# A change to a kernel

A Trainium2 kernel in raw Bass. Each change is traced through the code before it is run; then its result is given, and at the end why.

## The inputs

From the reference program:

~~~python
D_MODEL = 1024
BATCH = 1
SEQ = 1024
DEPTH = 1
CTX_LEN = 256
GRID_W = 64
D_MIX = D_MODEL
W_A = D_MIX // 4
W_B = D_MIX // 4
W_C = D_MIX // 4
W_D = D_MIX - W_A - W_B - W_C
MLSTM_HEADS = 4
MLSTM_HD = W_A // MLSTM_HEADS
MLSTM_CHUNK = 64
SGU_GROUPS = 4
SGU_GD = W_B // SGU_GROUPS
SGU_CHUNK = 128
CONV_WIDTH = 31
CONV_PAD = CONV_WIDTH // 2
S5_P = 16
S5_GROUPS = W_D // S5_P
S5_N = 64
D_FF = -(-8 * D_MODEL // (3 * 256)) * 256
ALPHA = (2 * DEPTH) ** 0.25
BETA = (8 * DEPTH) ** -0.25
LN_EPS = 1e-5
OFF_B = 4 * W_A + 4 * MLSTM_HEADS
OFF_C = OFF_B + 2 * W_B
OFF_D = OFF_C + 2 * W_C
P_IN = OFF_D + W_D
_first_inputs = first_inputs
_narrow_inputs = first_inputs
EPS = 1e-6
CONV_WIDTH_2 = 4
MIX_WIDTH = 2 * D_MODEL
ATT_HEAD_DIM = 64
ATT_WIDTH = MIX_WIDTH // 4
ATT_HEADS = ATT_WIDTH // ATT_HEAD_DIM
Q_BLOCK = 128
SSD_HEAD_DIM = 64
SSD_WIDTH = MIX_WIDTH // 2
SSD_HEADS = SSD_WIDTH // SSD_HEAD_DIM
SSD_GROUPS = 2
SSD_STATE = 128
SSD_CHUNK = 128
DT_MIN = 0.001
def setup_inputs(seed=0):
    out = dict(first_inputs(seed))
    for name, value in second_inputs(seed + 1).items():
        if name != "x":
            out[name + "_2"] = value
    return out
def setup_inputs(seed=0):
    import zlib
    import numpy as np
    out = dict(_drawn_inputs(seed))
    spreads = {}
    factors = {'s5_glu_b': 8.0,
     'norm_g_2': 6.458,
     'q_norm_g_2': 8.0,
     'k_norm_g_2': 8.0,
     'forget_b_2': 8.0,
     'ssd_conv_b_2': 64.0,
     'ssd_dt_bias_2': 2.919,
     'ssd_d_2': 200.0,
     'ssd_norm_g_2': 47.361,
     'lru_conv_b_2': 8.0,
     'lru_w_a_2': 6.585,
     'lru_b_a_2': 200.0,
     'lru_w_x_2': 3.319,
     'lru_b_x_2': 64.0}
    for name, (base, spread) in spreads.items():
        noise = np.random.default_rng([zlib.crc32(name.encode()), seed]).standard_normal(out[name].shape)
        drawn = base * np.exp(spread * noise) if base else spread * noise
        out[name] = jnp.asarray(drawn.astype(out[name].dtype))
    for name, factor in factors.items():
        out[name] = (out[name] * factor).astype(out[name].dtype)
    return out
~~~

## The kernel

This version passes the check below. Parts that the changes do not touch are left out, as marked.

~~~python
import math
from contextlib import ExitStack, contextmanager
import concourse.bass as bass
from concourse import mybir
P = 128
F32 = mybir.dt.float32
ALU = mybir.AluOpType
ACT = mybir.ActivationFunctionType
AX = mybir.AxisListType.X
PSB = 512
D = 1024
KT = D // P
T = 1024
NT = T // P
HALF = 512
# ... lines 16 to 34 left out
EPS = 1e-6
ATT_W, ATT_H, ATT_HD = 512, 8, 64
SSD_W, SSD_H, SSD_P, SSD_G, SSD_N, SSD_C = 1024, 16, 64, 2, 128, 128
# ... lines 38 to 60 left out
    def view(self, at, *shape, parts=P):
        n = math.prod(shape)
        assert at + n <= self.size, (at, shape)
        if at < X0:
            assert at + n <= X0
            v = self.t[0:parts, at:at + n]
        else:
            v = self.work[0:parts, at - X0:at - X0 + n]
        if len(shape) == 2:
            v = v.rearrange("p (a b) -> p a b", b=shape[1])
        elif len(shape) == 3:
            v = v.rearrange("p (a b c) -> p a b c", b=shape[1], c=shape[2])
        return v
# ... lines 74 to 94 left out
M_WX = M_SC2 + 8
M_SMALL = M_WX + 32
# ... lines 97 to 160 left out
def rounded(nc, S, name, at, *shape):
    return nc.alloc_sbuf_tensor_at(name, [P, *shape], FR, offset=S.base + 4 * at)
def psum(nc, ctx, name, *shape):
    return ctx.enter_context(nc.psum_tensor(name, [P, *shape], F32))
def col(S, name, i=0, n=1, parts=slice(0, P)):
    at, _ = COL[name]
# ... lines 167 to 169 left out
def stage_constants(nc, I, S):
    with memory(S) as ctx:
        s = semaphores(nc, S, ctx, "c", "memset masks rows x0 x1 cin turned x_out h_out cols silu dve")
        m = semaphores(nc, S, ctx, "ca", "w0 w1 w2 w3 w4 w5 w6 w7 done rowc rowd turned zero pick")
        A = S.arena
# ... lines 175 to 198 left out
        with block_of(nc, S) as block:
# ... lines 200 to 218 left out
            def _(act):
                n = 0
                for p, pack in enumerate(PACKS):
                    at = 0
                    for name, k in pack:
# ... lines 224 to 228 left out
                        else:
                            flat = {1: "a -> a", 2: "a b -> (a b)", 3: "a b c -> (a b c)"}[len(a.shape)]
# ... lines 231 to 237 left out
                for j in range(3):
                    part = slice(32 * j, 32 * j + 2)
                    nc.scalar.activation(pick[part, :], S.ident[part, part], ACT.Copy).then_inc(m.pick, 1)
# ... lines 241 to 257 left out
            def _(pool):
                pool.memset(S.ident, 0.0).then_inc(s.memset, 1)
                for t in (S.ones, S.t_le, S.t_ge, S.t_lt, S.t_gt):
                    pool.memset(t, 1.0).then_inc(s.memset, 1)
                pool.memset(S.mean, 1.0 / D).then_inc(s.memset, 1)
# ... lines 263 to 270 left out
            def _(pe):
# ... lines 272 to 300 left out
                for p, pack in enumerate(PACKS):
                    k = sum(n for _, n in pack)
                    pe.transpose(ps[:, p, 0:k], rows[0:k, p, :], S.ident[0:k, 0:k]).then_inc(s.turned, 1)
# ... lines 304 to 320 left out
            def _(dve):
# ... lines 322 to 349 left out
                nc.vector.tensor_tensor(S.mod[:, 0:n, :], pt[:, 0:2 * n].rearrange("p (a b) -> p a b", b=2),
                                        S.cols[:, at:at + n].unsqueeze(2).broadcast_to([P, n, 2]), ALU.add).then_inc(s.dve, 1)
# ... lines 352 to 373 left out
def stage_mlstm(nc, I, S):
    A = S.arena
# ... lines 376 to 382 left out
    W = A.view(z, 4, 4 * P)
# ... lines 384 to 402 left out
    with memory(S) as ctx:
        s = semaphores(nc, S, ctx, "ml", "kt ktc vs st stc rows dd m0 m1 scores w ahead states intra inter scaled sum dve"
# ... lines 405 to 408 left out
        with block_of(nc, S) as block:
            @block.tensor
            def _(pe):
# ... lines 412 to 421 left out
                def out(i):
                    if i == 0:
                        pe.wait_ge(s.states, NT - 1)
                        pe.wait_ge(s.ahead, NT - 1)
                        pe.wait_ge(s.stc, NT + 1)
                    else:
                        pe.wait_ge(s.scaled, i)
                    for a in range(2):
                        for e in range(2):
                            mm = pe.matmul(pE[:, e, a * 2 * V1:(a + 1) * 2 * V1], S.z[part[e], a, i * P:(i + 1) * P],
                                           CS[part[e], i, a, :, :].rearrange("p d v -> p (d v)"), start=True, stop=True)
                    mm.then_inc(s.inter, 1)
                    if i:
                        pe.wait_ge(s.sum, i)
                    for d in range(2):
                        pe.wait_ge(s.w, 2 * i + d + 1)
                        for h in range(HEADS):
                            a, e = h // 2, h % 2
                            mm = pe.matmul(pI[:, e, (2 * a + d) * V1:(2 * a + d + 1) * V1],
                                           W[:, 2 * (i % 2) + d, (2 * e + a) * P:(2 * e + a + 1) * P],
                                           S.vt[:, i * HEADS + h, :], start=True, stop=True)
                    mm.then_inc(s.intra, 1)
# ... lines 444 to 467 left out
                mm.then_inc(s.st, 1)
                pe.wait_ge(s.ktc, 4)
                for i in range(NT):
# ... lines 471 to 479 left out
                    mm.then_inc(s.st, 1)
# ... lines 481 to 497 left out
            def _(pool):
                for n, i in enumerate(order):
                    if n >= 2:
                        pool.wait_ge(s.st, n - 1)
# ... lines 502 to 514 left out
            def _(act):
                def state(i):
                    act.wait_ge(s.st, i + 2)
                    nc.scalar.activation(PS[:, i, :, :, :].rearrange("p a d v -> p (a d v)"),
                                         pE[:, (i + 1) % 2, 0:4 * V1], ACT.Copy).then_inc(s.stc, 1)
                act.wait_ge(s.st, 1)
# ... lines 521 to 544 left out
                def root(r):
                    act.wait_ge(s.var, r + 1)
                    nc.scalar.activation(rs[:, r, :], rs[:, r, :], ACT.Sqrt).then_inc(s.root, 1)
# ... lines 548 to 554 left out
            def _(dve):
# ... lines 556 to 606 left out
                def norm(r):
                    dve.wait_ge(s.root, r + 1)
                    step(nc.vector.reciprocal(rs[:, r, :], rs[:, r, :]))
                    nc.vector.tensor_tensor(heads(r), heads(r), rs[:, r, :].unsqueeze(2).broadcast_to([P, 8, HD]), ALU.mult)\
                        .then_inc(s.normed, 1)
# ... lines 612 to 657 left out
def s5_views(S):
    A = S.arena
    V = Views()
    DT = 2 * KT
    NS = S5CC + S5C
    V.N_CA = 2 * DT * 9 * S5P
    V.CA0 = X0
    V.ca = [A.view(X0 + i * DT * 9 * S5P, DT, 9 * S5P) for i in range(2)]
    z = KC0 + DT * 9 * S5P
    V.pw = [A.view(z + i * DT * 9, 9, DT) for i in range(2)]
    z += 2 * DT * 9
    V.bb = [A.view(z + i * DT * S5P, DT, S5P) for i in range(2)]
    z += 2 * DT * S5P
    V.p = [A.view(z + i * DT, DT) for i in range(9)] + [A.view(WR0 + 10368 + i * DT, DT) for i in range(15)]
    assert z + 9 * DT <= SV0
    V.wv = [A.view(Z0 + i * 2048, DT, S5L * S5P) for i in range(2)]
    V.T = [A.view(SV0, S5G, P), A.view(X0 + V.N_CA, S5G, P)]
    V.Kb = A.view(U50, S5G, P)
    V.K = A.view(U5C0, S5G, P)
    V.wvT = [A.view(SV0 + i * 2048, DT, P) for i in range(2)]
    V.tab = [A.view(X0 + i * DT * NS, DT, NS) for i in range(2)]
    V.UT = A.view(X0 + 2 * DT * NS, S5G, S5C + 2 * S5CC)
    V.Uj = A.view(U50, 2, S5L * (S5C + 2 * S5CC)).rearrange("p m (j c) -> p m j c", j=S5L)
    V.st = [A.view(SV0 + i * DT * NS, DT, NS) for i in range(2)]
    V.ca_back = Z0 + 6 * T
    V.w_back = WR0 + 4 * T
    V.wv0 = A.view(V.w_back + 2176, 2, KT * P)
    V.Km = A.view(V.w_back + 2176 + 2048, S5G, P)
    V.yc = A.view(V.w_back + 2176, S5L, W_MIX)
    V.ys = A.view(V.w_back, 2, T)
    return V
def stage_front(nc, I, S):
    V = s5_views(S)
    A = S.arena
    DT, NS = 2 * KT, S5CC + S5C
# ... lines 693 to 726 left out
    at = SV0
# ... lines 728 to 745 left out
    st, mv, var = A.view(z, NT, 6), A.view(z + 48, NT, 2), A.view(z + 64, NT)
# ... lines 747 to 763 left out
    with memory(S) as ctx:
        s = semaphores(nc, S, ctx, "fr", "w0 w1 w2 w3 wt wd wk ws rows done free kept u ut h_d h_a wv0")
# ... lines 766 to 779 left out
        with block_of(nc, S) as block:
            @block.sync
            def _(sp):
# ... lines 783 to 795 left out
                sp.dma_start(S.kept[0], A.view(X0, TILE8)).then_inc(s.kept, 16)
# ... lines 797 to 835 left out
            def _(pe):
# ... lines 837 to 975 left out
                pe.transpose(pt[:, 64:64 + S5G], drow.rearrange("g j p -> g (j p)"),
                             S.ident[0:S5G, 0:S5G]).then_inc(p.turned, 1)
# ... lines 978 to 1014 left out
            def _(act):
# ... lines 1016 to 1038 left out
                for n, (_, _, rows, cols, kind, i) in enumerate(jobs):
# ... lines 1040 to 1064 left out
                    if n == 12:
                        for h in range(2):
                            act.wait_ge(c.root, h + 1)
                            nc.scalar.activation(rs[:, cut[h]], rs[:, cut[h]], ACT.Sqrt).then_inc(c.inverse, 1)
                    if n == 14:
                        act.wait_ge(g.root, 1)
                        nc.scalar.activation(var, var, ACT.Sqrt).then_inc(g.root, 1)
# ... lines 1072 to 1094 left out
            def _(dve):
# ... lines 1096 to 1124 left out
                def input_output_weights():
# ... lines 1126 to 1145 left out
                    dve.wait_ge(s.kept, 16)
# ... lines 1147 to 1384 left out
def stage_s5(nc, I, S):
    V = s5_views(S)
    A = S.arena
    DT = 2 * KT
    NS = S5CC + S5C
# ... lines 1390 to 1397 left out
    st = A.view(SV0, 2, DT, NS)
# ... lines 1399 to 1410 left out
    with memory(S) as ctx:
# ... lines 1412 to 1417 left out
        with block_of(nc, S) as block:
# ... lines 1419 to 1521 left out
            def _(act):
                act.wait_ge(m.zero, 3)
                for j in range(3):
                    part = slice(32 * j, 32 * j + 2)
                    nc.scalar.activation(pick[part, :], S.ident[part, part], ACT.Copy).then_inc(m.pick, 1)
# ... lines 1527 to 1555 left out
            def _(dve):
                done = 0
                for n in range(0, DT, 2):
                    way = slice(None) if n < KT else slice(None, None, -1)
                    tre = [tr[:, n + i, :][:, way].unsqueeze(1).broadcast_to([P, 2, NS]) for i in range(2)]
                    tim = [ti[:, n + i, :][:, way].unsqueeze(1).broadcast_to([P, 2, NS]) for i in range(2)]
# ... lines 1562 to 1581 left out
                    for i in range(2):
                        dve.wait_ge(s.dve, done + 2 + i + 1)
                        nc.vector.tensor_tensor(w[i], g[i], tim[i], ALU.mult)
                        nc.vector.tensor_tensor(st[:, :, n + i, :], g[i], tre[i], ALU.mult).then_inc(s.dve, 1)
                    for i in range(2):
                        dve.wait_ge(s.dve, done + 4 + i + 1)
                        nc.vector.tensor_tensor(st[:, 0, n + i, :], st[:, 0, n + i, :], w[i][:, 1, :], ALU.add)
                        c = nc.vector.tensor_tensor(st[:, 1, n + i, :], st[:, 1, n + i, :], w[i][:, 0, :], ALU.subtract)
# ... lines 1590 to 1611 left out
                chain(nc.vector.tensor_tensor(S.mod[:, a:a + n, :], pt[:, 0:2 * n].rearrange("p (a b) -> p a b", b=2),
                                              S.cols[:, at + a:at + a + n].unsqueeze(2).broadcast_to([P, n, 2]), ALU.add))
# ... lines 1614 to 1623 left out
XC0 = C0
ZS0 = XC0 + 12 * T
XT0 = ZS0 + NT * SSD_W
BT0 = XT0 + NT * SSD_W
YY0 = BT0 + NT * SSD_G * SSD_N
SM0 = XC0 + 22 * T + 6 * KT * P * 11 // 8 + 4 * HALF + 400
assert YY0 + 2048 <= SM0 and SM0 + 944 <= SIZE
# ... lines 1631 to 1636 left out
def stage_back(nc, I, S):
    here = lambda name, at, *shape: nc.alloc_sbuf_tensor_at(name, [P, *shape], F32, offset=S.base + 4 * at)
    h_part = S.first_half
    at = X0 + TILE8
    hid_part = rounded(nc, S, "hid_part", at, 2, FT, HALF)
    x_old = here("x_old", at, KT, T)
    y1_part = rounded(nc, S, "y1_part", at + TILE8, 2, KT, HALF)
    x_new = here("x_new", XC0 + 8 * T, KT, HALF)
    at += 2 * FT * HALF
    assert at == XC0 + 22 * T
    w_part = rounded(nc, S, "w_part", at, 2, 2, KH, P)
# ... lines 1648 to 1659 left out
    kept_in = S.kept[0].rearrange("p (k t) -> p k t", t=T)
    kept = S.kept[1].rearrange("p (k t) -> p k t", t=T)
# ... lines 1662 to 1681 left out
    with ExitStack() as ctx:
# ... lines 1683 to 1687 left out
        po, pn = others[:, 0:2, :], others[:, 2:4, :]
        next_part = SsdProjection(nc, I, S, ctx, pi, others, [w_raw[:, i].rearrange("p k c -> p (k c)") for i in range(2)],
                                  s.lo, s.used, s.hid_lo, sent)
        with nc.Block() as block:
            @block.sync
            def _(sp):
# ... lines 1694 to 1698 left out
                next_part.sync(sp)
            @block.gpsimd
            def _(pool):
# ... lines 1702 to 1705 left out
                for half in range(2):
                    for g in range(2):
                        pool.wait_ge(s.final, KT * half + 4 * g + 4)
                        pool.dma_start(kept[:, 4 * g:4 * g + 4, cut[half]],
                                       x_new[:, 4 * g:4 * g + 4, :] if half else r[:, 4 * g:4 * g + 4, cut[0]])\
# ... lines 1711 to 1716 stand in the diff
                    pe.wait_ge(s.lo, n + 1)
                    for k in range(kt):
                        if k == 4 and middle:
# ... lines 1720 to 1739 left out
                for half in range(2):
                    for m in range(WO):
# ... lines 1742 to 1753 left out
                        three(po[:, m % 2, :], n, KT, lambda b, k: y_part[half][:, b, k, :], True, True, middle)
                        if n == 10:
                            variance(0, range(3, 6))
                for half in range(2):
# ... lines 1758 to 1772 left out
                    for m in range(KT):
                        o = 2 * WO + KT * half + m
                        pe.wait_ge(s.out, o - 1)
                        for j in range(2):
# ... lines 1777 to 1779 left out
                            three(po[:, m % 2, :], first_of(half) + IN + 2 * m + j, KH,
# ... lines 1781 to 1783 left out
                next_part.first_half(pe, 0)
                variance(4, range(KT))
                next_part.first_half(pe, 1)
                next_part.first_half(pe, 2)
                variance(5, range(KT), 0)
                next_part.first_half(pe, 3)
                next_part.tensor(pe, s.rest)
            @block.scalar
            def _(act):
# ... lines 1793 to 1822 left out
                def root(g):
                    act.wait_ge(s.root, g + 1)
                    nc.scalar.activation(rs, rs, ACT.Sqrt).then_inc(s.sqrt, 1)
# ... lines 1826 to 1916 left out
            def _(dve):
# ... lines 1918 to 1953 left out
                def root(g, bank=1, eps=LN_EPS):
                    dve.wait_ge(s.var, VAR_MM[g + 1])
                    nc.vector.tensor_scalar(rs, pn[:, bank, :], 1.0 / D, eps, ALU.mult, ALU.add).then_inc(s.root, 1)
# ... lines 1957 to 1990 left out
                def out(half, m):
                    dve.wait_ge(s.x, KT * half + m + 1)
                    dve.wait_ge(s.used, first_of(half) + IN + 2 * m + 2)
                    nc.vector.scalar_tensor_tensor(out=r[:, m, cut[half]], in0=po[:, m % 2, :],
                                                   scalar=S.mod[:, m + 40, 0:1], in1=r[:, m, cut[half]],
                                                   op0=ALU.mult, op1=ALU.add).then_inc(s.out, 1)
# ... lines 1997 to 2025 left out
                for half in range(2):
                    base = first_of(half)
                    for p in range(FT + 1):
# ... lines 2029 to 2062 left out
                        if half and p == 18:
                            root(3, 0, EPS)
# ... lines 2065 to 2080 left out
                    if half:
                        next_part.lo(dve, 0)
# ... lines 2083 to 2086 left out
                next_part.zero(dve)
                next_part.lo(dve, 1)
                center(3, 1, range(4, KT))
                next_part.lo(dve, 2)
# ... lines 2091 to 2093 left out
                next_part.lo(dve, 3)
                root(5, 0, EPS)
# ... lines 2096 to 2101 left out
                next_part.vector(dve)
# ... lines 2103 to 2109 left out
class Pieces:
    def __init__(self, nc, S, name, at, slots, cap):
        self.cap, self.slots = cap, slots
        self.raw = [S.arena.view(at + i * cap, cap) for i in range(2)]
        self.part = rounded(nc, S, f"{name}_part", at + 2 * cap, slots, 2, cap)
# ... lines 2115 to 2124 left out
def ssd_small(S):
    A = S.arena
    V = Views()
    V.dtok, V.dt, V.adt, V.et, V.e, V.ln, V.ww = (A.view(SM0 + 128 * i, NT, SSD_H) for i in range(7))
    V.dtb, V.alog, V.dsk = (A.view(SM0 + 896 + 16 * i, SSD_H) for i in range(3))
    V.ea, V.ds = (A.view(M_SMALL + 128 * i, NT, SSD_H) for i in range(2))
    return V
class SsdProjection:
    QN, N_SC, N, CAP = 256, 12, 20, 1088
    def __init__(self, nc, I, S, ctx, ps, pt, raw, raw_taken, slot_taken, small_free, stored):
        self.nc, self.I, self.S, self.ps, self.pt, self.raw = nc, I, S, ps, pt, raw
        self.raw_taken, self.slot_taken, self.small_free, self.stored = raw_taken, slot_taken, small_free, stored
        A = S.arena
        self.w = I["w_in_2"].rearrange("l (k p) n -> p (l k) n", p=P)
        self.V = ssd_small(S)
        self.xc = A.view(XC0, 12, T)
        self.pads = [A.view(ZS0 + j * (T + 4), T + 4) for j in range(4)]
        self.zs = A.view(ZS0, NT, SSD_W)
        self.xt = A.view(XT0, NT, SSD_W)
        self.bt = A.view(BT0, NT, SSD_G * SSD_N)
# ... lines 2145 to 2150 stand in the diff
                                              " turned fa fd")
    def width(self, n):
        return self.QN + SSD_H if n in (12, 13) else self.QN
# ... lines 2154 to 2179 left out
    def sync(self, sp):
        s, w, V = self.s, self.w, self.V
        for n in range(self.N):
# ... lines 2183 to 2189 left out
            else:
# ... lines 2191 to 2195 left out
                if self.width(n) > self.QN:
                    sp.dma_start(dst[:, :, self.QN:], w[:, rows, DT_OFF:DT_OFF + SSD_H]).then_inc(landed, 16)
            if n == 4:
                sp.wait_ge(self.small_free, 2 * FT)
                for dst, name in ((V.dtb, "ssd_dt_bias_2"), (V.alog, "ssd_a_log_2"), (V.dsk, "ssd_d_2")):
                    sp.dma_start(dst, self.I[name].broadcast_to([P, SSD_H])).then_inc(s.in_, 16)
    def tile(self, pe, n, h, ready=None):
        s, S, u = self.s, self.S, self.unit(n, h)
# ... lines 2204 to 2216 left out
    def tensor(self, pe, ready):
        s, S, ps, pt = self.s, self.S, self.ps, self.pt
# ... lines 2219 to 2223 left out
        for x in range(4):
# ... lines 2225 to 2235 left out
            if x == 1:
                pe.wait_ge(s.adt, 1)
                for n, m in enumerate((S.t_le, S.t_gt, S.ones)):
                    mm = pe.matmul(pt[:, 0, n * P:(n + 1) * P], m, self.V.adt.rearrange("p c h -> p (c h)"),
# ... lines 2240 to 2243 left out
        for n, (m, h) in enumerate(self.jobs):
            if n >= 4:
                pe.wait_ge((s.fd, s.fa)[n % 2], (n - 4) // 2 + 1)
            for i in range(4):
                t = pe.transpose(pt[:, n % 4, i * P:(i + 1) * P], self.xc[:, m, (4 * h + i) * P:(4 * h + i + 1) * P],
                                 S.ident)
# ... lines 2250 to 2252 left out
    def place(self, m, h):
        return self.xt[:, 4 * h:4 * h + 4, m * P:(m + 1) * P] if m < 8 else \
            self.bt[:, 4 * h:4 * h + 4, (m - 8) * P:(m - 7) * P]
# ... lines 2256 to 2264 left out
    def scalar(self, act):
        nc, s, V = self.nc, self.s, self.V
# ... lines 2267 to 2280 left out
        for x, q in enumerate(self.quarters):
            n = self.N_SC + 2 * x
            for i in range(NT):
                u = 2 * self.N_SC + NT * x + i
                act.wait_ge(s.done, u + 1)
                if x == 0:
                    nc.scalar.activation(V.dtok[:, i, :], self.ps[:, u % 4, self.QN:self.QN + SSD_H], ACT.Copy)
# ... lines 2288 to 2299 left out
            if x == 2:
                act.wait_ge(s.sums, 1)
                for n, dst in enumerate((V.ea, V.ds, V.et)):
                    nc.scalar.activation(dst, self.pt[:, 0, n * P:(n + 1) * P].rearrange("p (c h) -> p c h", h=SSD_H),
                                         ACT.Exp).then_inc(s.ea, 1)
        for n, (m, h) in enumerate(self.jobs):
# ... lines 2306 to 2311 stand in the diff
    def vector(self, dve):
        nc, S, s, V = self.nc, self.S, self.s, self.V
        taps = lambda m, k: col(S, "ssd_conv_w_2", 12 * k + m)
# ... lines 2315 to 2331 left out
        step(nc.vector.tensor_tensor(V.dt, V.dtok, V.dtb.unsqueeze(1).broadcast_to([P, NT, SSD_H]), ALU.add))
        step(nc.vector.tensor_scalar(V.ww, V.dt, -1.0, None, ALU.mult))
        nc.vector.tensor_tensor(V.e, V.ww, V.dt, ALU.min).then_inc(s.act, 1)
# ... lines 2335 to 2337 left out
        log1p_tail(step, nc, V.e, V.ln, V.ww, V.ww)
        step(nc.vector.tensor_scalar(V.dt, V.dt, 0.0, None, ALU.max))
        step(nc.vector.tensor_tensor(V.dt, V.dt, V.ww, ALU.add))
        step(nc.vector.tensor_scalar(V.alog, V.alog, -1.0, None, ALU.mult))
        nc.vector.tensor_tensor(V.adt, V.dt, V.alog.unsqueeze(1).broadcast_to([P, NT, SSD_H]), ALU.mult)\
# ... lines 2343 to 2348 stand in the diff
                dve.wait_ge(s.turned, n + 1)
                nc.vector.tensor_copy(self.place(m, h), self.ps_of(n)).then_inc(s.fd, 1)
def stage_lru(nc, I, S):
    A = S.arena
    w = I["w_in_2"].rearrange("l (k p) n -> p (l k) n", p=P)
    xc, r, g, m2 = (A.view(Z0 + i * 4 * T, 4, T) for i in range(4))
    W = Pieces(nc, S, "lj", Z0 + 16 * T, 4, T)
    bd = A.view(W.end, 8, P)
    e, ln, ww, cl = (A.view(W.end + T + i * 4, 4) for i in range(4))
# ... lines 2358 to 2362 left out
    with memory(S) as ctx:
# ... lines 2364 to 2368 left out
        with block_of(nc, S) as block:
# ... lines 2370 to 2413 left out
            def _(act):
# ... lines 2415 to 2457 left out
                for m in range(4):
                    act.wait_ge(s.sq, m + 1)
                    nc.scalar.activation(m2[:, m, :], m2[:, m, :], ACT.Sqrt).then_inc(s.root, 1)
# ... lines 2461 to 2464 left out
            def _(dve):
# ... lines 2466 to 2471 left out
                step(nc.vector.tensor_scalar(ww, lam, -1.0, None, ALU.mult))
                nc.vector.tensor_tensor(e, ww, lam, ALU.min).then_inc(s.act, 1)
# ... lines 2474 to 2479 left out
                log1p_tail(step, nc, e, ln, ww, ww)
                step(nc.vector.tensor_scalar(cl, lam, -1.0, 0.0, ALU.mult, ALU.max))
                step(nc.vector.tensor_tensor(cl, cl, ww, ALU.add))
# ... lines 2483 to 2515 left out
def stage_project_att(nc, I, S):
    A = S.arena
# ... lines 2518 to 2520 left out
    W = Pieces(nc, S, "aj", VB0 + 6 * T, 4, 4 * FW)
# ... lines 2522 to 2527 left out
    f, e, ln, ww = fw
# ... lines 2529 to 2538 left out
    with memory(S) as ctx:
        s = semaphores(nc, S, ctx, "aj", "r0 r1 hi lo done free bias act exped dve logs rows one squared mean eps root")
# ... lines 2541 to 2544 left out
        with block_of(nc, S) as block:
# ... lines 2546 to 2563 left out
            def _(pe):
                def mean(m):
                    pe.wait_ge(s.squared, m + 1)
                    if m:
                        pe.wait_ge(s.eps, m)
                    for h in range(2):
                        mm = pe.matmul(pm[:, h, :], S.blk, sq[:, h * HALF:(h + 1) * HALF], start=True, stop=True)
                    mm.then_inc(s.mean, 1)
# ... lines 2572 to 2604 left out
            def _(act):
# ... lines 2606 to 2610 left out
                def root(m):
                    act.wait_ge(s.eps, m + 1)
                    nc.scalar.activation(rs[:, m % 2, :], rs[:, m % 2, :], ACT.Sqrt).then_inc(s.root, 1)
# ... lines 2614 to 2632 left out
                for m in range(12):
# ... lines 2634 to 2644 left out
                    if m < 8:
                        act.wait_ge(s.free, U0 + 2 * m + 2)
                        if m:
                            act.wait_ge(s.mean, m)
# ... lines 2649 to 2652 left out
            def _(dve):
# ... lines 2654 to 2666 left out
                nc.vector.tensor_tensor(e, ww, f, ALU.min).then_inc(s.act, 1)
# ... lines 2668 to 2670 left out
                nc.vector.tensor_tensor(ww, ww, f, ALU.subtract).then_inc(s.logs, 1)
                step(nc.vector.memset(one, 1.0))
                step(nc.vector.tensor_scalar(gq, col(S, "q_norm_g_2"), ATT_HD ** -0.5, None, ALU.mult))
                def divide(m):
                    dve.wait_ge(s.mean, m + 1)
                    nc.vector.tensor_scalar(rs[:, m % 2, :], pm[:, :, :].rearrange("p a b -> p (a b)"), EPS, None, ALU.add)\
                        .then_inc(s.eps, 1)
# ... lines 2678 to 2691 left out
def stage_attention(nc, I, S):
    A = S.arena
# ... lines 2694 to 2707 left out
    at = C0 + T
# ... lines 2709 to 2720 left out
    W = S.w_fo = Pieces(nc, S, "fo", FX0, 2, 2 * T)
# ... lines 2722 to 2751 left out
    with memory(S) as ctx:
        s = semaphores(nc, S, ctx, "at", "set ct ctc q_d q_a consts scores late early logits m hi x turned mr soft exped pv num sums to"
# ... lines 2754 to 2757 left out
        po = psum(nc, ctx, "at_o", 2, PSB)
# ... lines 2759 to 2768 left out
        with block_of(nc, S) as block:
# ... lines 2770 to 2789 left out
            def _(pe):
# ... lines 2791 to 2809 left out
                pe.wait_ge(s.consts, 2)
# ... lines 2811 to 2853 left out
            def _(act):
# ... lines 2855 to 2860 left out
                def numerators(n):
# ... lines 2862 to 2864 left out
                    for e in range(2):
                        nc.scalar.activation(num[part[e], n % 2, :], po[part[e], e, :], ACT.Copy).then_inc(s.num, 1)
# ... lines 2867 to 2895 left out
                for e in range(2):
                    nc.scalar.activation(inv[part[e], (H - 1) % 2, :], po[part[1 - e], e, :], ACT.Copy).then_inc(s.num, 1)
# ... lines 2898 to 2917 left out
            def _(dve):
# ... lines 2919 to 2923 left out
                nc.vector.tensor_scalar(late, S.t_ge, -1.0, 1e30, ALU.add, ALU.mult)
                nc.vector.tensor_scalar(early, S.t_le, -1.0, 1e30, ALU.add, ALU.mult)
                for e in range(2):
                    nc.vector.tensor_tensor(pick_r[rows[e], :], S.ident[rows[e], 64 * e:64 * e + 8],
                                            S.ident[rows[e], 64 * e + 32:64 * e + 40], ALU.add)
                step(nc.vector.memset(X, 0.0))
                step(nc.vector.memset(mx, -3.0e38))
                for e in range(2):
                    nc.vector.tensor_tensor(c_r[64 * e + 32:64 * e + 40, :], S.crow, c_r[0:8, :].bitcast(F32),
                                            ALU.subtract).then_inc(s.consts, 1)
                nc.vector.tensor_copy(qk_r[1][:, :], qk[:, 1, :]).then_inc(s.q_d, 1)
                def sums(n):
# ... lines 2936 to 2938 left out
                    for e in range(2):
                        row = slice(64 - 64 * e, 65 - 64 * e)
                        nc.vector.tensor_copy(sm[row, n % 2, :], po[row, e, :]).then_inc(s.sums, 1)
# ... lines 2942 to 2997 left out
def stage_ssd(nc, I, S):
    A = S.arena
    NC, HG = T // SSD_C, SSD_H // SSD_G
    zs = A.view(ZS0, NT, SSD_W)
    xt = A.view(XT0, NT, SSD_W)
    bt = A.view(BT0, NT, SSD_G * SSD_N)
    xc = A.view(XC0, 12, T)
    V = ssd_small(S)
    dt, adt, ea, ds, et, dsk = V.dt, V.adt, V.ea, V.ds, V.et, V.dsk
    at = XC0
    R = A.view(at, SSD_H, P)
    E = [A.view(at + 2048 * (1 + i), SSD_H, P) for i in range(2)]
    xds = A.view(at + 6144, SSD_W)
# ... lines 3011 to 3020 stand in the diff
    flat = lambda v: v.rearrange("p a b -> p (a b)")
    gn, _ = COL["ssd_norm_g_2"]
    with memory(S) as ctx:
        s = semaphores(nc, S, ctx, "ss", "consts sent R skip xdt xds G seg E M offs decayed added Y summed y_ok kept st_mm"
                                      " upd sq ms root inv diag turned outa outd")
# ... lines 3026 to 3028 left out
        po = psum(nc, ctx, "ss_o", 2, PSB)
        with block_of(nc, S) as block:
            @block.sync
            def _(sp):
                for c in range(NC):
                    sp.wait_ge(s.outa, 4 * c + 4)
                    sp.wait_ge(s.outd, c + 1)
                    sp.dma_start(S.kept_mix[0][:, c * SSD_W:(c + 1) * SSD_W], zs[:, c, :]).then_inc(s.sent, 16)
                sp.wait_ge(s.sent, 16 * NC)
# ... lines 3038 to 3057 stand in the diff
                    tok = slice(c * P, (c + 1) * P)
                    if c:
                        pe.wait_ge(s.M, 2 * c)
                    for g in range(SSD_G):
# ... lines 3062 to 3068 stand in the diff
                            pe.wait_ge(s.E, u - 2)
                        pe.matmul(pa[:, u % 3, :], S.t_gt, R[:, 4 * q:4 * q + 4, :].rearrange("p h l -> p (h l)"),
                                  start=True, stop=False)
                        pe.matmul(pa[:, u % 3, :].rearrange("p (h l) -> p h l", l=P), ident_r[:, :],
                                  early_r[:, :].unsqueeze(1).broadcast_to([P, 4, P]), start=False, stop=True)\
                            .then_inc(s.seg, 1)
                def turn(c):
                    pe.wait_ge(s.diag, 2 * c + 2)
                    for k in range(8):
# ... lines 3078 to 3089 stand in the diff
                            mm = pe.matmul(po[:, g, :], xc[:, 10 + g, tok], st[:, g * HALF:(g + 1) * HALF],
                                           start=True, stop=True)
                        mm.then_inc(s.offs, 1)
                    pe.wait_ge(s.xdt, c + 1)
                    if c >= 2:
                        pe.wait_ge(s.outa, 4 * c - 4)
                        pe.wait_ge(s.outd, c - 1)
                    for h in range(SSD_H):
                        if h % HG == 0:
                            pe.wait_ge(s.M, 2 * c + h // HG + 1)
# ... lines 3100 to 3112 stand in the diff
                pe.wait_ge(s.outa, 4 * NC - 4)
                pe.wait_ge(s.outd, NC - 1)
                turn(NC - 1)
            @block.scalar
            def _(act):
                def decays(c):
                    for q in range(4):
                        u = 4 * c + q
                        act.wait_ge(s.seg, u + 1)
                        if c >= 2:
                            act.wait_ge(s.Y, c - 1)
                        nc.scalar.activation(E[c % 2][:, 4 * q:4 * q + 4, :],
                                             pa[:, u % 3, :].rearrange("p (h l) -> p h l", l=P), ACT.Exp)\
                            .then_inc(s.E, 1)
                def out(c):
                    act.wait_ge(s.turned, c + 1)
# ... lines 3129 to 3152 stand in the diff
                        dve.wait_ge(s.E, 4 * c + 2 * g + 2)
                        e = E[c % 2][:, g * HG:(g + 1) * HG, :]
                        nc.vector.tensor_tensor(e, e, pg[:, g * P:(g + 1) * P].unsqueeze(1).broadcast_to([P, HG, P]),
                                                ALU.mult).then_inc(s.M, 1)
                def norm(c):
                    dve.wait_ge(s.root, c + 1)
                    nc.vector.reciprocal(ms[:, c, :], ms[:, c, :]).then_inc(s.inv, 1)
                    dve.wait_ge(s.inv, c + 1)
# ... lines 3161 to 3167 stand in the diff
                    nc.vector.tensor_tensor(zs[:, c, HALF:].rearrange("p (k t) -> p k t", t=P),
                                            pd[:, 1, :].rearrange("p (k t) -> p k t", t=P),
                                            S.cols[:, gn + 4:gn + 8].unsqueeze(2).broadcast_to([P, 4, P]), ALU.mult)\
# ... lines 3171 to 3208 stand in the diff
def stage_out(nc, I, S):
    A = S.arena
    w = I["w_out_2"].rearrange("l (k p) n -> p (l k) n", p=P)
    HI = [rounded(nc, S, f"fo_hi{i}", Z0 + 4 * i * T, 4, T) for i in range(4)]
    LO = [rounded(nc, S, f"fo_lo{i}", H0 + 4 * i * T, 4, T) for i in range(4)]
    W = S.w_fo
# ... lines 3215 to 3218 left out
    kept = S.kept[1].rearrange("p (k t) -> p k t", t=T)
# ... lines 3220 to 3231 left out
    with memory(S) as ctx:
# ... lines 3233 to 3236 left out
        with block_of(nc, S) as block:
            @block.sync
            def _(sp):
# ... lines 3240 to 3244 left out
                for n in range(KT):
# ... lines 3246 to 3248 left out
                    sp.dma_start(x2[n % 2], kept[:, n, :]).then_inc(xs[n % 2], 16)
# ... lines 3250 to 3258 left out
            def _(pe):
                def turn(n):
# ... lines 3261 to 3263 left out
                    for i in range(NT):
                        t = pe.transpose(pt[:, 2 * (n % 2) + i // 4, (i % 4) * P:(i % 4 + 1) * P], r[:, i * P:(i + 1) * P],
                                         S.ident)
# ... lines 3267 to 3333 left out
    A = S.arena
    S.xT = A.view(X0, KT, T)
    S.ctxT = A.view(C0, KT, TC)
    S.z = A.view(Z0, Z_TILES, T)
    S.kct = A.view(KC0, NTC, W_MIX)
    S.vt = A.view(VT0, (NT + NTC) * HEADS, HD + 1)
    S.gates = A.view(GT0, NT + NTC, 16)
    S.sv = A.view(SV0, NT, W_MIX)
    S.htok = A.view(Z0 + 10 * T, NT * HEADS, HD).rearrange("p (i h) d -> p i h d", h=HEADS)
    S.crow = A.view(C0, T)[0:ATT_H, :]
def build(nc, I, out, upto=99, dumps=()):
    used_semaphores[0] = 0
    with ExitStack() as ctx:
        S = Views()
        S.group = None
        S.base = -(-nc.sbuf_base // 32) * 32
        arena = ctx.enter_context(nc.sbuf_tensor("arena", [P, X0], F32))
        A = S.arena = Arena(arena, SIZE)
        S.ident, S.ones, S.mean, S.t_le, S.t_ge, S.t_lt, S.t_gt, S.blk = (
            A.view(m, P) for m in (M_IDENT, M_ONES, M_MEAN, M_TLE, M_TGE, M_TLT, M_TGT, M_BLK))
        S.cols = A.view(M_COLS, N_COLS)
        S.mod = A.view(M_MOD, 48, 2)
        S.cs = A.view(M_CS, KT, 2)
        S.sc1 = A.view(M_SC1, KT, 2)
        S.sc2 = A.view(M_SC2, KT)
        S.x_w, S.x_b, S.h_w, S.h_b = (A.view(M_WX + 8 * i, KT) for i in range(4))
        S.hT = A.view(H0, KT, T)
        S.yT = S.hT
        S.a = A.view(M_SMALL, NT + NTC, 8)
        S.expn = A.view(M_SMALL + 80, NT, 8)
        S.u = A.view(M_SMALL + 144, NT + NTC, 8)
        S.w_in = A.view(M_SMALL + 224, NT, 8).rearrange("p i (e a d) -> p i e a d", e=2, a=2)
        S.floor = A.view(M_SMALL + 288, NT, 8).rearrange("p i (e a d) -> p i e a d", e=2, a=2)
        S.decay = A.view(M_SMALL + 352, NT, 4)
        S.M = [A.view(H0 + d * T, T)[0:8, :] for d in range(2)]
        S.out = out
        S.kept = [nc.dram_tensor(f"kept_{i}", (P, TILE8), F32, kind="Internal").ap() for i in range(2)]
        S.spill = nc.dram_tensor("spilled", (P, 10752), F32, kind="Internal").ap()
        S.kept_u = nc.dram_tensor("kept_u", (P, 2, S5L, S5C + 2 * S5CC), F32, kind="Internal").ap()
        S.sums = [nc.dram_tensor(f"sums_{i}", (2 * ATT_H, 2, HALF), F32, kind="Internal").ap() for i in range(2)]
        S.kept_mix = [nc.dram_tensor(f"kept_mix_{i}", (P, k * T), F32, kind="Internal").ap() for i, k in enumerate((8, 4))]
        S.first_half = rounded(nc, S, "h_part", X0, 2, KT, HALF)
        S.second_half = rounded(nc, S, "h2_part", H0, KT, T)
        S.h2 = lambda part, k, at, n: S.first_half[:, part, k, at:at + n] if at < HALF else \
# ... lines 3378 to 3410 left out
~~~

## The check

Each version is built for the chip and then run in the instruction-level simulator with its race detector on. The run must end, and the outputs must be finite and agree with the reference within bounds. A version can fail by a data race, a semaphore race, a deadlock, NaN or inf, wrong values, a read of memory that it has not written, or a refusal by the build. The simulator fills memory that was never written with NaN and refuses most reads of bytes that still belong to an earlier tile.

## Change 1, to the kernel above

~~~diff
--- before.py
+++ after.py
@@ -1711,6 +1711,7 @@
                             .then_inc(sent[g], 16)
                 for g in range(2):
                     pool.wait_ge(sent[g], 32)
+                next_part.gpsimd(pool)
             @block.tensor
             def _(pe):
                 def three(bank, n, kt, moving, first, last, middle=None):
@@ -2145,6 +2146,9 @@
         w0, size = XC0 + 22 * T, KH * P
         places = (w0 + 640, w0 + 2 * size, ZS0 + 8 * T, w0 + 6 * size, ZS0 + 4 * (T + 4))
         self.parts = [rounded(nc, S, f"sj_part{i}", at, 2, self.CAP) for i, at in enumerate(places)]
+        S.ss_ident = rounded(nc, S, "ss_ident", YY0 + 2048, P)
+        S.ss_early = rounded(nc, S, "ss_early", YY0 + 2048 + 128, P)
+        self.R = A.view(XC0, SSD_H, P)
         self.quarters = [3, 0, 1, 2]
         self.jobs = [(m, h) for m in range(10) for h in range(2)]
         self.s = semaphores(nc, S, ctx, "sj", "r0 r1 hi lo done free taps conv zero silu in_ act exped dve adt sums ea"
@@ -2306,6 +2310,12 @@
             if n % 2:
                 act.wait_ge(s.turned, n + 1)
                 nc.scalar.activation(self.place(m, h), self.ps_of(n), ACT.Copy).then_inc(s.fa, 1)
+    def gpsimd(self, pool):
+        s, S, V = self.s, self.S, self.V
+        pool.wait_ge(s.adt, 1)
+        pool.wait_ge(s.turned, 4)
+        pool.tensor_tensor(self.R, S.t_le.unsqueeze(1).broadcast_to([P, SSD_H, P]),
+                           V.adt[:, 0, :].unsqueeze(2).broadcast_to([P, SSD_H, P]), ALU.mult)
     def zero(self, dve):
         for j in range(4):
             self.nc.vector.memset(self.pads[j][:, 0:4], 0.0).then_inc(self.s.zero, 1)
@@ -2343,6 +2353,8 @@
             .then_inc(s.adt, 1)
         for n in (18, 19):
             self.lo(dve, n)
+        nc.vector.tensor_copy(S.ss_ident[:, :], S.ident)
+        nc.vector.tensor_scalar(S.ss_early[:, :], S.t_le, -1.0, 1e30, ALU.add, ALU.mult)
         dve.wait_ge(s.done, 2 * self.N_SC + 4 * NT)
         for n, (m, h) in enumerate(self.jobs):
             if n % 2 == 0:
@@ -3011,10 +3023,10 @@
     st = A.view(at + 7168, SSD_W)
     yy = [A.view(YY0 + i * 1024, SSD_W) for i in range(2)]
     at = YY0 + 2048
-    ident_r = rounded(nc, S, "ss_ident", at, P)
-    early_r = rounded(nc, S, "ss_early", at + 128, P)
+    ident_r, early_r = S.ss_ident, S.ss_early
     diag = A.view(at + 256, 2, P)
     ms = A.view(M_SMALL + 256, NC, 2)
+    eps = A.view(M_SMALL + 272, 2)
     assert at + 512 <= SM0
     bh = lambda v: v.unsqueeze(2).broadcast_to([P, SSD_H, SSD_P])
     hd = lambda v: v.rearrange("p (h d) -> p h d", d=SSD_P)
@@ -3038,20 +3050,20 @@
             @block.gpsimd
             def _(pool):
                 for c in range(NC):
-                    if c:
-                        pool.wait_ge(s.seg, 4 * c)
-                    pool.tensor_tensor(R, S.t_le.unsqueeze(1).broadcast_to([P, SSD_H, P]),
-                                       adt[:, c, :].unsqueeze(2).broadcast_to([P, SSD_H, P]), ALU.mult)\
-                        .then_inc(s.R, 1)
                     if c >= 2:
                         pool.wait_ge(s.sq, 2 * c - 2)
                     pool.tensor_tensor(hd(yy[c % 2]), hd(xt[:, c, :]), bh(dsk), ALU.mult).then_inc(s.skip, 1)
                     pool.wait_ge(s.skip, c + 1)
                     pool.tensor_tensor(hd(xt[:, c, :]), hd(xt[:, c, :]), bh(dt[:, c, :]), ALU.mult).then_inc(s.xdt, 1)
-                    pool.wait_ge(s.xdt, c + 1)
-                    if c:
-                        pool.wait_ge(s.st_mm, c)
-                    pool.tensor_tensor(hd(xds), hd(xt[:, c, :]), bh(ds[:, c, :]), ALU.mult).then_inc(s.xds, 1)
+                    if c + 1 < NC:
+                        pool.wait_ge(s.seg, 4 * c + 4)
+                        pool.tensor_tensor(R, S.t_le.unsqueeze(1).broadcast_to([P, SSD_H, P]),
+                                           adt[:, c + 1, :].unsqueeze(2).broadcast_to([P, SSD_H, P]), ALU.mult)\
+                            .then_inc(s.R, 1)
+                        pool.wait_ge(s.xdt, c + 1)
+                        if c:
+                            pool.wait_ge(s.st_mm, c)
+                        pool.tensor_tensor(hd(xds), hd(xt[:, c, :]), bh(ds[:, c, :]), ALU.mult).then_inc(s.xds, 1)
             @block.tensor
             def _(pe):
                 def decays(c):
@@ -3062,7 +3074,8 @@
                         mm = pe.matmul(pg[:, g * P:(g + 1) * P], xc[:, 8 + g, tok], xc[:, 10 + g, tok],
                                        start=True, stop=True)
                     mm.then_inc(s.G, 1)
-                    pe.wait_ge(s.R, c + 1)
+                    if c:
+                        pe.wait_ge(s.R, c)
                     for q in range(4):
                         u = 4 * c + q
                         if u >= 3:
@@ -3078,12 +3091,9 @@
                         t = pe.matmul(pd[:, k // 4, (k % 4) * P:(k % 4 + 1) * P], zs[:, c, k * P:(k + 1) * P],
                                       diag[:, k // 4, :], start=True, stop=True)
                     t.then_inc(s.turned, 1)
-                pe.wait_ge(s.consts, 2)
                 decays(0)
                 for c in range(NC):
                     tok = slice(c * P, (c + 1) * P)
-                    if c + 1 < NC:
-                        decays(c + 1)
                     if c:
                         pe.wait_ge(s.upd, c)
                         for g in range(SSD_G):
@@ -3100,13 +3110,18 @@
                         o = pd[:, h // HG, (h % HG) * SSD_P:(h % HG + 1) * SSD_P]
                         mm = pe.matmul(o, E[c % 2][:, h, :], xt[:, c, h * SSD_P:(h + 1) * SSD_P], start=True, stop=True)
                     mm.then_inc(s.Y, 1)
-                    pe.wait_ge(s.xds, c + 1)
-                    if c:
-                        pe.wait_ge(s.added, c)
-                    for g in range(SSD_G):
-                        mm = pe.matmul(po[:, g, :], bt[:, c, g * P:(g + 1) * P], xds[:, g * HALF:(g + 1) * HALF],
-                                       start=True, stop=True)
-                    mm.then_inc(s.st_mm, 1)
+                    if c == 0:
+                        decays(1)
+                    if c + 1 < NC:
+                        pe.wait_ge(s.xds, c + 1)
+                        if c:
+                            pe.wait_ge(s.added, c)
+                        for g in range(SSD_G):
+                            mm = pe.matmul(po[:, g, :], bt[:, c, g * P:(g + 1) * P], xds[:, g * HALF:(g + 1) * HALF],
+                                           start=True, stop=True)
+                        mm.then_inc(s.st_mm, 1)
+                    if c + 2 < NC:
+                        decays(c + 2)
                     if c:
                         pe.wait_ge(s.y_ok, c + 1)
                         turn(c - 1)
@@ -3129,24 +3144,26 @@
                     for k in range(4):
                         nc.scalar.activation(zs[:, c, k * P:(k + 1) * P], pd[:, 0, k * P:(k + 1) * P], ACT.Copy,
                                              scale=S.cols[:, gn + k:gn + k + 1]).then_inc(s.outa, 1)
+                def root(c):
+                    act.wait_ge(s.ms, c + 1)
+                    nc.scalar.activation(ms[:, c, :], ms[:, c, :], ACT.Sqrt).then_inc(s.root, 1)
                 decays(0)
+                decays(1)
                 for c in range(NC):
-                    if c >= 2:
-                        out(c - 2)
-                    if c + 1 < NC:
-                        decays(c + 1)
+                    if c + 2 < NC:
+                        decays(c + 2)
                     for g in range(2):
                         act.wait_ge(s.y_ok, c + 1)
                         nc.scalar.activation(yy[c % 2][:, g * HALF:(g + 1) * HALF], zs[:, c, g * HALF:(g + 1) * HALF],
                                              ACT.Square, accum_out=ms[:, c, g:g + 1]).then_inc(s.sq, 1)
-                    act.wait_ge(s.ms, c + 1)
-                    nc.scalar.activation(ms[:, c, :], ms[:, c, :], ACT.Sqrt).then_inc(s.root, 1)
+                    if 0 < c < NC - 1:
+                        out(c - 1)
+                    root(c)
                 out(NC - 2)
                 out(NC - 1)
             @block.vector
             def _(dve):
-                nc.vector.tensor_copy(ident_r[:, :], S.ident).then_inc(s.consts, 1)
-                nc.vector.tensor_scalar(early_r[:, :], S.t_le, -1.0, 1e30, ALU.add, ALU.mult).then_inc(s.consts, 1)
+                nc.vector.memset(eps, EPS).then_inc(s.consts, 1)
                 def products(c):
                     dve.wait_ge(s.G, c + 1)
                     for g in range(SSD_G):
@@ -3161,7 +3178,7 @@
                     if c:
                         dve.wait_ge(s.turned, c)
                     for g in range(2):
-                        nc.vector.tensor_scalar(diag[:, g, :], S.ident, ms[:, c, g:g + 1], None, ALU.mult)\
+                        nc.vector.tensor_tensor(diag[:, g, :], S.ident, ms[:, c, g:g + 1].broadcast_to([P, P]), ALU.mult)\
                             .then_inc(s.diag, 1)
                 def out(c):
                     dve.wait_ge(s.turned, c + 1)
@@ -3171,38 +3188,45 @@
                         .then_inc(s.outd, 1)
                 def mean(c):
                     dve.wait_ge(s.sq, 2 * c + 2)
-                    nc.vector.tensor_scalar(ms[:, c, :], ms[:, c, :], 1.0 / HALF, EPS, ALU.mult, ALU.add).then_inc(s.ms, 1)
+                    if c == 0:
+                        dve.wait_ge(s.consts, 1)
+                    nc.vector.scalar_tensor_tensor(out=ms[:, c, :], in0=ms[:, c, :], scalar=1.0 / HALF, in1=eps,
+                                                   op0=ALU.mult, op1=ALU.add).then_inc(s.ms, 1)
                 products(0)
                 for c in range(NC):
                     y = yy[c % 2]
+                    if 0 < c < NC - 1:
+                        products(c + 1)
                     if c >= 2:
                         out(c - 2)
-                    if c + 1 < NC:
-                        products(c + 1)
+                    if c:
+                        mean(c - 1)
                     dve.wait_ge(s.skip, c + 1)
                     if c:
-                        norm(c - 1)
                         dve.wait_ge(s.offs, c)
                         nc.vector.tensor_tensor(hd(flat(po[:, :, :])), hd(flat(po[:, :, :])), bh(ea[:, c, :]), ALU.mult)\
                             .then_inc(s.decayed, 1)
                         dve.wait_ge(s.decayed, c)
                         nc.vector.tensor_tensor(y, y, flat(po[:, :, :]), ALU.add).then_inc(s.added, 1)
-                        nc.vector.tensor_tensor(hd(st), hd(st), bh(et[:, c, :]), ALU.mult).then_inc(s.kept, 1)
+                        if c + 1 < NC:
+                            nc.vector.tensor_tensor(hd(st), hd(st), bh(et[:, c, :]), ALU.mult).then_inc(s.kept, 1)
+                        norm(c - 1)
                         dve.wait_ge(s.added, c)
-                    else:
-                        nc.vector.memset(V.ww[:, 0, 0:1], 0.0).then_inc(s.kept, 1)
                     dve.wait_ge(s.Y, c + 1)
                     nc.vector.tensor_tensor(flat(pd[:, :, :]), flat(pd[:, :, :]), y, ALU.add).then_inc(s.summed, 1)
                     dve.wait_ge(s.summed, c + 1)
                     nc.vector.tensor_tensor(zs[:, c, :], flat(pd[:, :, :]), zs[:, c, :], ALU.mult).then_inc(s.y_ok, 1)
-                    dve.wait_ge(s.st_mm, c + 1)
-                    if c:
-                        dve.wait_ge(s.kept, c + 1)
-                        k = nc.vector.tensor_tensor(st, st, flat(po[:, :, :]), ALU.add)
-                    else:
-                        k = nc.vector.tensor_copy(st, flat(po[:, :, :]))
-                    k.then_inc(s.upd, 1)
-                    mean(c)
+                    if c == 0:
+                        products(1)
+                    if c + 1 < NC:
+                        dve.wait_ge(s.st_mm, c + 1)
+                        if c:
+                            dve.wait_ge(s.kept, c)
+                            k = nc.vector.tensor_tensor(st, st, flat(po[:, :, :]), ALU.add)
+                        else:
+                            k = nc.vector.tensor_copy(st, flat(po[:, :, :]))
+                        k.then_inc(s.upd, 1)
+                mean(NC - 1)
                 norm(NC - 1)
                 out(NC - 2)
                 out(NC - 1)
~~~

### Trace

1. The hunks, in order.
- `stage_back` gpsimd: adds `next_part.gpsimd(pool)` after the `sent` waits.
- `SsdProjection.__init__`: allocates `S.ss_ident` at `YY0 + 2048`, `S.ss_early` 128 words on, and `self.R` at `XC0` (2048 words).
- New method `gpsimd`: waits `adt` 1 and `turned` 4, then writes R for chunk 0.
- `vector`: writes both constants after `lo(18)` and `lo(19)`, before the wait on `s.done`.
- `stage_ssd`: reuses those names and adds `eps` at `M_SMALL + 272`.
- Pool: R(c+1) comes after xdt(c), and the last xds goes. PE: decays are reordered, the consts wait goes, and `s.R` counts shift by one.
- Act: two decays run ahead, `root` is a function, `out(c - 1)` replaces `out(c - 2)`.
- DVE: eps memset, scalar_tensor_tensor mean, a broadcast diag, reordered products/mean/norm, `kept` counts shift, the last state update goes.

2. R in the projection. `self.R` covers XC0..XC0+2048, which is xc rows m=0 and 1. Jobs are `(m, h) for m in range(10) for h in range(2)`, so jobs 0 to 3 are exactly m=0,1. The DVE and act waits on `s.turned` are `n + 1`, one increment per job. Count 4 therefore means PE has read both rows. `adt` 1 covers the scalar operand. Later jobs read m≥2. This access closes on `pool.wait_ge(s.turned, 4)`.

3. Does anything order that R, and the constants, before `decays(0)` in the next stage? None of the three writes has an increment. The crossing is the end of the block, whose body is printed only in part. No fault can be charged here.

4. Where do the constants lie? With T=1024: ZS0 = XC0+12T, XT0 = XC0+20T, BT0 = XC0+28T, YY0 = XC0+30T. YY0+2048 = XC0+32768. So ss_ident is XC0+[32768, 32896) and ss_early is XC0+[32896, 33024). SM0 is 22528 + 8448 + 2048 + 400 = 33424, so the small tensors are clear.

5. What else uses these words during the projection? `places` has `w0 + 6 * size`. The SM0 formula and `rounded(..., 2, 2, KH, P)` give FT=22 and KH=11, so size = 1408. Then w0 + 6*size = 22528 + 8448 = 30976. Each part is `2, self.CAP` = 2176 words, so parts[3] is XC0+[30976, 33152). Both constants lie wholly inside it, at offsets 1792 to 2048. The second plane starts at offset 1088, so they fall at 704 to 960 of that plane.

6. Is that range of the plane used by a weight piece? CAP 1088 is 4 × 272, and 272 is `QN + SSD_H`. Pieces from 12 on come in pairs per quarter (`n = self.N_SC + 2 * x`), four k rows each. A 256-wide piece fills 4 × 256 = 1024 words. 704 to 960 is inside it.

7. Is a late piece in parts[3]? The line choosing a place for piece n is left out, so this is inferred from the printed addresses. parts[4] is ZS0+4112..6288. Quarter output goes to zs, whose token tile 4 spans ZS0+4096..5120, and quarter 3, the first done, has columns 768 and up. Writing it would hit parts[4], so parts[4] appears unusable for pieces 12 to 19. parts[3], by contrast, begins where the stage's temporaries begin, so it is unsuited to the first pieces: `next_part.lo(dve, 3)` precedes `root(5, 0, EPS)`. The natural reading is that piece 3 uses parts[4] and later pieces 7, 11, 15, 19 use parts[3]. A plain modulus of 5 would instead put 18 in parts[3]. Either reading has parts[3] holding one of the last pieces.

8. Is PE finished with it when DVE writes? The DVE order is:
`for n in (18, 19): self.lo(dve, n)`
`nc.vector.tensor_copy(S.ss_ident[:, :], S.ident)`
`nc.vector.tensor_scalar(S.ss_early[:, :], ...)`
`dve.wait_ge(s.done, 2 * self.N_SC + 4 * NT)`.
The last count is 24 + 32 = 56. Units 48 to 55 belong to x=3 and read pieces 18 and 19. PE can start with piece 19 only after its lo is written, and DVE then goes straight to the copy. Nothing between `lo(19)` and the copy waits for PE; the only wait that covers it comes too late. The PE read of the low plane and the DVE write are unordered. Timing does not rescue it either: eight units of matmuls cannot all precede a copy issued directly after the operand's last write. If the write lands first, low weights become identity entries and -1e30.

9. Is another source of order possible? `s.adt` precedes the two lo calls and says nothing about x=3. Any free wait inside `lo(18)` or `lo(19)` concerns the previous occupants of a slot, not these pieces. The suspicion stands, subject to the unseen slot rule.

10. stage_ssd semaphores, c=0. PE: decays(0) without R; Y(0); decays(1) waits M 2 and R 1. Pool issues R(1) after seg 4, then xds(0). DVE does y_ok(0), then products(1) on G 2, E 8; act's decays(1) gives E 8 before sq(0). st_mm 1 then lets upd 1. decays(2) waits M 4 (products(1)) and R 2 (pool c=1, after seg 8). No cycle.

11. Middle trip c=2. Pool waits sq 2, from act c=0. PE waits outa 4 and outd 1; act ran `out(0)` at c=1 after turned 1, DVE `out(0)` at c=2. DVE: products(3), out(0), mean(1) on sq 4, then norm(1) on root 2, which act issues after ms 2. E[c%2] for decays(4) waits Y 3, issued before PE's decays(4). Closes.

12. Last trip c=7. No R, xds, st_mm or upd is made, and no wait asks for one; `kept` now counts from c=1 and is waited as c. PE's outa 24 is met by out(5) at act c=6. The tail's outa 28 is met by `out(NC - 2)`. Closes.

13. `eps`: ms is M_SMALL+256..272, and eps starts at 272; its memset has consts 1, waited in `mean` at c=0. The diag broadcast has both SBUF inputs starting at partition 0, the same quadrant. Legal.

14. Weighing: the reordered recurrence holds together. The fault is the DVE write of `S.ss_ident`/`S.ss_early` into parts[3] ahead of the `s.done` wait, against PE's reads of a late weight piece. With the race detector on, that would be reported before wrong values are compared. The reservation is the unprinted slot choice. The forecast is a data race.

Verdict before the run: it fails with a data race (chance of passing: 27 in 100).

### Result

The version failed with a data race.

~~~text
RaceCondition: Single-core race (core 0)
WRITE(ss_ident_3651) without proper synchronization with prior op WRITE(sj_part3_3649) which is DVE instruction #1288, but this WRITE is only synchronized with DVE instructions through #1285.
Prior Instruction I-11693 : DVE TensorTensor wait:S[sj_hi]>=20 out=[dt.float32r@sj_part3_3649_set+1088:[[2176, 128], [1, 1024]]] in=[dt.float32@w_raw_3625_set+1408:[[2816, 128], [1, 1024]], dt.float32@sj_part3_3649_set:[[2176, 128], [1, 1024]]] op=AluOpType.subtract  update:S[sj_lo]++1
Current Instruction I-11694 : DVE TensorCopy out=[dt.float32r@ss_ident_3651_set:[[128, 128], [1, 128]]] in=[dt.float32@arena_set:[[10240, 128], [1, 128]]] 
~~~

## Trying a fix

Step 8 found it: the DVE copy into `ss_ident` follows the final `sj_part3` low-plane write, with `sj_hi` at 20, hence piece 19. DVE is synchronized only through #1285, before #1288. Both constants need the `s.done` wait ahead of them.

~~~diff
--- before.py
+++ after.py
@@ -2354,7 +2354,7 @@
         for n in (18, 19):
             self.lo(dve, n)
+        dve.wait_ge(s.done, 2 * self.N_SC + 4 * NT)
         nc.vector.tensor_copy(S.ss_ident[:, :], S.ident)
         nc.vector.tensor_scalar(S.ss_early[:, :], S.t_le, -1.0, 1e30, ALU.add, ALU.mult)
-        dve.wait_ge(s.done, 2 * self.N_SC + 4 * NT)
         for n, (m, h) in enumerate(self.jobs):
             if n % 2 == 0:
~~~

Count 56 comes after PE has consumed piece 19, and PE could start that piece only after its low plane was written. The wait therefore orders both constant writes after the old DVE writes and the PE reads. No count or address changes. The reordered recurrence closed in steps 10 to 12. What remains is a hidden fault at the unprinted stage crossing, where the constants and Pool's first R carry no increment. A pass is likely. Chance of passing: 77 in 100.

The patched version passed the check.

The run confirms that the patch cures the fault; the patched version was not run on a chip. It gives up only the overlap of the two constant writes with the projection's matmuls, and keeps them hoisted. That PE starts piece 19 after its low plane is written was a guess at left-out lines, which the pass supports. No run tested Pool's first R alone.

## Why change 1 failed

The deciding rule comes from the message: DVE queue order alone does not order two DVE writes to the same bytes. Before the change both constants were written in `stage_ssd`, past the end of the projection's block, so that crossing likely protected them.

A chip would likely be harmed too: engines run independently by the Trainium skill's page "Trainium Architecture — The Big Picture", and PE would likely still read piece 19's low weights after identity and -1e30 entries replaced them (not run).

The trace in hindsight. The forecast of a data race was right. Steps 4 to 8 decided it: the overlap and the missing wait before the copy. The reported pair differs from the trace's: the message names DVE's own low-plane write against the copy, while step 8 named the PE read, a second conflict that the same wait removes. Step 7 guessed the slot rule because the choosing line is left out; the message settles that piece 19 sits in parts[3]. Step 3's block crossing was left open; the pass of the patched version, which keeps those writes without increments, clears it for the simulator only. The recurrence checks of steps 10 to 12 also fit that pass.

To carry over. When a constant's write is hoisted into an earlier stage, compute its byte range against every buffer that stage still uses. Where they overlap, the new write must be ordered after the buffer's last write, even one from the same engine, and after its last read. One wait may cover both, as here.
